# A change to a kernel

A Trainium2 kernel in Tile. Each change is traced through the code before it is run; then its result is given, and at the end why.

## The inputs

From the reference program:

~~~python
D_MODEL = 1024
BATCH = 1
SEQ = 1024
DEPTH = 1
MEM_LEN = 256
DIFF_HEADS = 8
DIFF_HEAD_DIM = 64
DIFF_V_DIM = 2 * DIFF_HEAD_DIM
DIFF_QK_WIDTH = DIFF_HEADS * 2 * DIFF_HEAD_DIM
DIFF_WIDTH = DIFF_HEADS * DIFF_V_DIM
CONV_WIDTH = D_MODEL
CONV_K = 3
MEM_HEADS = 4
MEM_HEAD_DIM = 256
MEM_WIDTH = MEM_HEADS * MEM_HEAD_DIM
N_BRANCH = 3
D_FF = 4 * D_MODEL
Q_BLOCK = 128
NORM_EPS = 1e-6
MASK_VALUE = -1e30
SPLIT_SIZES = (DIFF_QK_WIDTH, DIFF_QK_WIDTH, DIFF_WIDTH, 3 * CONV_WIDTH, MEM_WIDTH, N_BRANCH * D_MODEL)
SPLIT_POINTS = tuple(int(v) for v in np.cumsum(SPLIT_SIZES)[:-1])
PROJ_WIDTH = int(sum(SPLIT_SIZES))
kernel_name = "hybrid_diffattn_shortconv_memxattn_block"
_drawn_inputs = setup_inputs
def setup_inputs(seed: int = 0) -> dict:
    key = jax.random.key(seed)
    ks = jax.random.split(key, 26)
    f32 = jnp.float32
    L = DEPTH
    def nrm(k, shape, scale):
        return jax.random.normal(k, shape, f32) * scale
    def gain(k, shape):
        return 1.0 + 0.05 * jax.random.normal(k, shape, f32)
    return {
        'x': nrm(ks[0], (BATCH, SEQ, D_MODEL), 1.0),
        'mem': nrm(ks[1], (BATCH, MEM_LEN, D_MODEL), 1.0),
        'norm_mix_g': gain(ks[2], (L, D_MODEL)),
        'norm_mem_g': gain(ks[3], (L, D_MODEL)),
        'w_in': nrm(ks[4], (L, D_MODEL, PROJ_WIDTH), D_MODEL ** -0.5),
        'b_gate': nrm(ks[5], (L, N_BRANCH * D_MODEL), 0.1),
        'q_norm_g': gain(ks[6], (L, DIFF_HEAD_DIM)),
        'k_norm_g': gain(ks[7], (L, DIFF_HEAD_DIM)),
        'lam_q1': nrm(ks[8], (L, DIFF_HEAD_DIM), 0.1),
        'lam_k1': nrm(ks[9], (L, DIFF_HEAD_DIM), 0.1),
        'lam_q2': nrm(ks[10], (L, DIFF_HEAD_DIM), 0.1),
        'lam_k2': nrm(ks[11], (L, DIFF_HEAD_DIM), 0.1),
        'subln_g': gain(ks[12], (L, DIFF_V_DIM)),
        'w_attn_o': nrm(ks[13], (L, DIFF_WIDTH, D_MODEL), DIFF_WIDTH ** -0.5),
        'conv_w': nrm(ks[14], (L, CONV_K, CONV_WIDTH), CONV_K ** -0.5),
        'w_conv_o': nrm(ks[15], (L, CONV_WIDTH, D_MODEL), CONV_WIDTH ** -0.5),
        'w_mem_kv': nrm(ks[16], (L, D_MODEL, 2 * MEM_WIDTH), D_MODEL ** -0.5),
        'mq_norm_g': gain(ks[17], (L, MEM_HEAD_DIM)),
        'mk_norm_g': gain(ks[18], (L, MEM_HEAD_DIM)),
        'w_mem_o': nrm(ks[19], (L, MEM_WIDTH, D_MODEL), MEM_WIDTH ** -0.5),
        'w_o': nrm(ks[20], (L, D_MODEL, D_MODEL), D_MODEL ** -0.5),
        'norm_mlp_g': gain(ks[21], (L, D_MODEL)),
        'w_mlp_in': nrm(ks[22], (L, D_MODEL, D_FF), D_MODEL ** -0.5),
        'w_mlp_out': nrm(ks[23], (L, D_FF, D_MODEL), D_FF ** -0.5),
    }
def setup_inputs(seed=0):
    import zlib
    import numpy as np
    out = dict(_drawn_inputs(seed))
    spreads = {}
    factors = {'norm_mem_g': 8.0,
     'k_norm_g': 2.818,
     'lam_k1': 24.24,
     'lam_q2': 8.0,
     'subln_g': 12.867,
     'mq_norm_g': 8.0,
     'mk_norm_g': 8.0,
     'norm_mlp_g': 3.69}
    for name, (base, spread) in spreads.items():
        noise = np.random.default_rng([zlib.crc32(name.encode()), seed]).standard_normal(out[name].shape)
        drawn = base * np.exp(spread * noise) if base else spread * noise
        out[name] = __import__('jax').numpy.asarray(drawn.astype(out[name].dtype))
    for name, factor in factors.items():
        out[name] = (out[name] * factor).astype(out[name].dtype)
    return out
~~~

## The kernel

This version passes the check below. Parts that the changes do not touch are left out, as marked.

~~~python
import math
from contextlib import ExitStack
import concourse.bass as bass
import concourse.tile as tile
from concourse import mybir
from concourse.masks import make_identity
from concourse._compat import with_exitstack
F32 = mybir.dt.float32
F32R = mybir.dt.float32r
BF16 = mybir.dt.bfloat16
AF = mybir.ActivationFunctionType
ALU = mybir.AluOpType
AX = mybir.AxisListType
PSUM = bass.MemoryType.PSUM
DRAM = bass.MemoryType.DRAM
P = 128
D = 1024
S = 1024
NT = S // P
KT = D // P
HEADS = 8
HD = 64
MEM = 256
MH = 4
MHD = 256
DFF = 4096
EPS = 1e-6
MASK = -1e30
BIG = 3.0e38
LAM_INIT = 0.8 - 0.6 * math.exp(-0.3 * 0)
# ... lines 31 to 34 left out
SLOTS = {"s": 22, "m": 8, "fw": 4}
def f(ap):
    return ap.bitcast(F32)
@with_exitstack
def tile_hybrid_block(ctx: ExitStack, tc: tile.TileContext, x, mem, norm_mix_g, norm_mem_g, w_in, b_gate,
                      q_norm_g, k_norm_g, lam_q1, lam_k1, lam_q2, lam_k2, subln_g, w_attn_o, conv_w, w_conv_o,
                      w_mem_kv, mq_norm_g, mk_norm_g, w_mem_o, w_o, norm_mlp_g, w_mlp_in, w_mlp_out, out):
    nc = tc.nc
    V, A, G = nc.vector, nc.scalar, nc.gpsimd
    def after(ins, prev):
        kind = mybir.DependencyInfo(mybir.DependencyClass.NoSync, mybir.DependencyReason.DATA)
        tc.add_manual_dep(ins.ins, prev.ins.name, kind, reason="order")
    class InOrder:
        def __init__(self):
            self.prev = None
        def __call__(self, ins):
            if self.prev is not None:
                after(ins, self.prev)
            self.prev = ins
            return ins
    class T:
        pin = InOrder()
        @classmethod
        def matmul(cls, *a, **kw):
            return cls.pin(nc.tensor.matmul(*a, **kw))
        @classmethod
        def transpose(cls, *a, **kw):
            return cls.pin(nc.tensor.transpose(*a, **kw))
    pin_load = InOrder()
    def load(dst, src):
        return pin_load(nc.sync.dma_start(dst, src))
    def store(dst, src):
        return nc.scalar.dma_start(dst, src)
    x, mem, out = x[0], mem[0], out[0]
    w_in, b_gate, conv_w = w_in[0], b_gate[0], conv_w[0]
    w_attn_o, w_conv_o, w_mem_o, w_o = w_attn_o[0], w_conv_o[0], w_mem_o[0], w_o[0]
    w_mem_kv, w_mlp_in, w_mlp_out = w_mem_kv[0], w_mlp_in[0], w_mlp_out[0]
    const = ctx.enter_context(tc.tile_pool(name="const", bufs=1))
    dram = ctx.enter_context(tc.tile_pool(name="dram", bufs=1, space=DRAM))
    sm = ctx.enter_context(tc.tile_pool(name="sm", bufs=1))
    pool = ctx.enter_context(tc.tile_pool(name="pool", bufs=1))
    psum = ctx.enter_context(tc.tile_pool(name="psum", bufs=2, space=PSUM))
    def slot(name, dtype=F32R, shape=(P, S), tag="s"):
        return pool.tile(list(shape), dtype, tag=tag, bufs=SLOTS[tag], name=name)
    def rowt(name, dtype=F32):
        return pool.tile([P, S], dtype, tag="e", bufs=3, name=name)
    def rawt(name, shape=(P, S)):
        return pool.tile(list(shape), F32, tag="raw", bufs=3, name=name)
    def whs(name):
        return pool.tile([P, 384], F32R, tag="wh", bufs=18, name=name)
    def small(tag, shape, dtype=F32, bufs=2):
        return pool.tile(list(shape), dtype, tag=tag, bufs=bufs, name=tag)
    def ps_mm(n=512):
        return psum.tile([P, n], F32, tag="mm", name="ps_mm")
    def ps_sc(n=S):
        return psum.tile([P, n], F32, tag="sc", name="ps_sc")
    def ps_tr():
        return psum.tile([P, 4, P], F32, tag="tr", name="ps_tr")
    ident = const.tile([P, P], F32, name="ident")
    make_identity(nc, ident)
    mask = const.tile([P, S], BF16, name="mask")
    maskf = small("sq", (P, P))
    G.memset(maskf, 0.0)
    G.affine_select(out=maskf, in_=maskf, compare_op=ALU.is_ge, fill=MASK, base=0, pattern=[[-1, P]],
# ... lines 99 to 101 left out
    mhalf = const.tile([P, 4], F32, name="mhalf")
    G.memset(mhalf, -0.5)
    warm = const.tile([P, 1], F32, name="warm")
    A.activation(warm, mhalf[:, 0:1], AF.Exp)
    def col(name, src, n):
        t = const.tile([P, n], F32, name=name)
        with nc.allow_non_contiguous_dma(reason="small gains"):
            nc.scalar.dma_start(t, src.rearrange("(k p) -> p k", p=P))
        return t
    def row(name, src, n):
        t = const.tile([P, n], F32, name=name)
        nc.scalar.dma_start(t, src.unsqueeze(0).broadcast_to([P, n]))
        return t
    def rstd_of(ss, n, width, tag):
        r = sm.tile([P, width], F32, tag=tag, bufs=3, name="r")
        G.tensor_scalar(r, ss, 1.0 / n, EPS, op0=ALU.mult, op1=ALU.add)
        G.tensor_tensor(out=r, in0=r, in1=mhalf[:, 0:width], op=ALU.pow)
        return r
    turn = [0]
    def split_lo(lo, raw, hi, eng=None):
        turn[0] += 1
        eng = eng or (V if turn[0] % 2 else G)
        eng.tensor_tensor(out=lo, in0=raw, in1=f(hi), op=ALU.subtract)
    def load_w(src, n, kind, eng=None):
        kt = src.shape[0] // P
        per = min((384 if kind == "wh" else S) // n, kt)
        nr = min(S // n, kt)
        sv = src.rearrange("(k p) n -> p k n", p=P)
        his, los = [], []
        for r0 in range(0, kt, nr):
            raw = rawt("raw", (P, nr, n))
            load(raw, sv[:, r0:r0 + nr, :])
            for k0 in range(0, nr, per):
                m = min(per, nr - k0)
                mk = whs if kind == "wh" else (lambda nm: slot(nm, tag=kind))
                hi, lo = (mk(nm)[:, 0:m * n].rearrange("p (k n) -> p k n", n=n) for nm in ("whi", "wlo"))
                for a in range(0, m, max(512 // n, 1)):
                    b = min(m, a + max(512 // n, 1))
                    A.copy(out=hi[:, a:b, :], in_=raw[:, k0 + a:k0 + b, :])
                    split_lo(lo[:, a:b, :], raw[:, k0 + a:k0 + b, :], hi[:, a:b, :], eng)
                for q in range(m):
                    his.append(hi[:, q, :])
                    los.append(lo[:, q, :])
        return his, los
    def mm3_steps(ps, lhs, rhs):
        n = len(lhs[0])
        for k in range(n):
            for i, (a, b) in enumerate(((0, 0), (0, 1), (1, 0))):
                T.matmul(ps, lhsT=lhs[a][k], rhs=rhs[b][k], start=k == 0 and i == 0, stop=k == n - 1 and i == 2)
                yield
    def mm3(ps, lhs, rhs):
        for _ in mm3_steps(ps, lhs, rhs):
            pass
    class ByTok:
        def __init__(self, name):
            self.name, self.z = name, {}
        def alloc(self, hf, tag="s"):
            for c in range(2):
                for kk in range(KT // 2):
                    self.z[c, hf, kk] = slot(f"{self.name}{c}{hf}{kk}", shape=(P, 2, 512), tag=tag)
        def tok(self, t):
            return [[self.z[c, t // 4, k // 2][:, k % 2, (t % 4) * P:(t % 4 + 1) * P] for k in range(KT)]
                    for c in range(2)]
        def half(self, hf):
            return [[self.z[c, hf, k // 2][:, k % 2, :] for k in range(KT)] for c in range(2)]
        def put(self, t, xn, parts=(0, 4)):
            sl = slice((t % 4) * P, (t % 4 + 1) * P)
            for k0 in parts:
                tp = ps_tr()
                for j in range(4):
                    T.transpose(tp[:, j, :], xn[:, (k0 + j) * P:(k0 + j + 1) * P], ident)
                dst = [[self.z[c, t // 4, (k0 + j) // 2][:, :, sl] for c in range(2)] for j in (0, 2)]
                for j in range(2):
                    A.copy(out=dst[j][0], in_=tp[:, 2 * j:2 * j + 2, :])
                for j in range(2):
                    V.tensor_tensor(out=dst[j][1], in0=tp[:, 2 * j:2 * j + 2, :], in1=f(dst[j][0]), op=ALU.subtract)
    class ByChan:
        def __init__(self):
            self.z = [[], []]
        def add(self, name, tags=("s", "s")):
            for c in range(2):
                self.z[c].append(slot(f"{name}{c}", tag=tags[c]))
            return self.z[0][-1], self.z[1][-1]
        def tok(self, t):
            return [[a[:, t * P:(t + 1) * P] for a in z] for z in self.z]
        def half(self, hf):
            return [[a[:, hf * 512:(hf + 1) * 512] for a in z] for z in self.z]
    def norm_rows(xt, g_row, step=D):
        ss = sm.tile([P, 1], F32, tag="ss1", bufs=3, name="ss")
        A.activation(small("osl", (P, S), BF16), xt, AF.Square, accum_out=ss)
        r = rstd_of(ss, D, 1, "r1")
        for n in range(0, D, step):
            a = xt[:, n:n + step]
            V.scalar_tensor_tensor(out=a, in0=a, scalar=r, in1=g_row[:, n:n + step], op0=ALU.mult, op1=ALU.mult)
        return xt
    def gain_row(g):
        t = slot("g_row", F32)
        load(t, g[0].unsqueeze(0).broadcast_to([P, D]))
        return t
    m_dram = dram.tile([KT, P, S], F32, name="m_dram")
    c_dram = dram.tile([KT, P, S], F32, name="c_dram")
    o_dram = dram.tile([KT, P, S], F32, name="o_dram")
    z_dram = dram.tile([3, KT, P, S], F32, name="z_dram")
    memT = [[slot(f"memT{c}{kq}", shape=(P, 4, MEM)) for kq in range(2)] for c in "hl"]
    mts = []
    for t in range(2):
        mts.append(rowt("memt"))
        load(mts[t], mem[t * P:(t + 1) * P, :])
        if t == 0:
            gm_row = gain_row(norm_mem_g)
    units = []
    for m in range(MH):
        units += [w_mem_kv[:, m * MHD:(m + 1) * MHD], w_mem_kv[:, D + m * MHD:D + (m + 1) * MHD]]
    units += [w_in[:, QM0 + m * MHD:QM0 + (m + 1) * MHD] for m in range(MH)]
    def load_unit(i):
        return load_w(units[i], MHD, "fw" if i % 2 else "wh")
    for t in range(2):
        mn = norm_rows(mts[t], gm_row, D // 2)
        if t == 0:
            w = load_unit(0)
        for k0 in range(0, KT, 4):
            tp = ps_tr()
            for j in range(4):
                T.transpose(tp[:, j, :], mn[:, (k0 + j) * P:(k0 + j + 1) * P], ident)
            hi, lo = (memT[c][k0 // 4][:, :, t * P:(t + 1) * P] for c in range(2))
            A.copy(out=hi, in_=tp)
            V.tensor_tensor(out=lo, in0=tp, in1=f(hi), op=ALU.subtract)
    def mem_tok(t):
        return [[memT[c][k // 4][:, k % 4, t * P:(t + 1) * P] for k in range(KT)] for c in range(2)]
    def normed(ps):
        ss = sm.tile([P, 1], F32, tag="ss1", bufs=3, name="ss")
        kn = small("qk", (P, MHD), bufs=3)
        A.activation(kn, ps, AF.Square, accum_out=ss)
        r = rstd_of(ss, MHD, 1, "r1")
        V.tensor_scalar(kn, ps, r, None, op0=ALU.mult)
        return kn
    mg = const.tile([P, 3, 2], F32, name="mg")
    with nc.allow_non_contiguous_dma(reason="small gains"):
        nc.scalar.dma_start(mg[:, 0, :], mq_norm_g[0].rearrange("(k p) -> p k", p=P))
        nc.scalar.dma_start(mg[:, 1, :], mk_norm_g[0].rearrange("(k p) -> p k", p=P))
    V.tensor_tensor(out=mg[:, 2, :], in0=mg[:, 0, :], in1=mg[:, 1, :], op=ALU.mult)
    V.tensor_scalar(mg[:, 2, :], mg[:, 2, :], MHD ** -0.5, None, op0=ALU.mult)
    kT = [[None] * MH, [None] * MH]
    vm = [[None] * MH, [None] * MH]
    hT = ByTok("hT")
    hT.alloc(0)
    hT.alloc(1)
    xns = {}
    def norm_x(t):
        xt = rowt("xt")
        load(xt, x[t * P:(t + 1) * P, :])
        xns[t] = norm_rows(xt, gx_row)
    def put_x(t):
        k0 = put.get(t, 0)
        put[t] = k0 + 4
        hT.put(t, xns[t], (k0,))
    put = {}
    gx_row = gain_row(norm_mix_g)
    norm_x(0)
    for m in range(MH):
        wn = load_unit(2 * m + 1)
        if m % 2 == 0:
            for z in (kT, vm):
                for c in range(2):
                    s_ = slot("kv", shape=(P, 2, 2, MEM), tag="m")
                    z[c][m], z[c][m + 1] = s_[:, 0, :, :], s_[:, 1, :, :]
        kns = []
        for t in range(2):
            ps = ps_sc(MHD)
            mm3(ps, mem_tok(t), w)
            kns.append(normed(ps))
            if m:
                put_x(2 * m - 2 + t)
        norm_x(2 * m + 1)
        w = load_unit(2 * m + 2)
        for t in range(2):
            ps = ps_mm(MHD)
            mm3(ps, mem_tok(t), wn)
            A.copy(out=vm[0][m][:, t, :], in_=ps)
            V.tensor_tensor(out=vm[1][m][:, t, :], in0=ps, in1=f(vm[0][m])[:, t, :], op=ALU.subtract)
            if t == 0:
# ... lines 283 to 298 left out
    def q_proj(i):
        m, t = i // NT, i % NT
        if t == 2 and m + 1 < MH:
            wq[m + 1] = load_unit(2 * MH + m + 1)
        ps = ps_mm(MHD)
        yield from mm3_steps(ps, hT.tok(t), wq[m])
        qns[i] = normed(ps)
    def run(gen, n=None):
        while n is None or n > 0:
            try:
                next(gen)
            except StopIteration:
                return
            if n is not None:
                n -= 1
    qns = {}
    pts = {}
    def mem_av(j):
        m, hf = j // 2, j % 2
        pT = pts.pop(j)
        ps = ps_sc().rearrange("p (d n) -> p d n", d=2)
        for d in range(2):
            mm3(ps[:, d, :], [[vm[c][m][:, i, d * P:(d + 1) * P] for i in range(2)] for c in range(2)],
                [[pT[c][:, i, :] for i in range(2)] for c in range(2)])
        om = slot("om", F32, (P, 2, 512))
        A.copy(out=om, in_=ps)
        store(m_dram[2 * m:2 * m + 2, :, hf * 512:(hf + 1) * 512].rearrange("d p s -> p d s"), om)
    gqk = const.tile([P, 4], F32, name="gqk")
# ... lines 327 to 330 left out
    V.tensor_tensor(out=gqk[:, 2:3], in0=gqk[:, 0:1], in1=gqk[:, 1:2], op=ALU.mult)
# ... lines 332 to 337 left out
    ls = const.tile([P, 4], F32, name="ls")
    lv4 = lv.rearrange("p (a b) d -> p a b d", a=2)
    V.tensor_tensor(out=lw, in0=lv4[:, :, 0, :], in1=lv4[:, :, 1, :], op=ALU.mult)
    V.tensor_reduce(out=ls[:, 0:2], in_=lw, axis=AX.X, op=ALU.add)
    A.activation(ls[:, 2:4], ls[:, 0:2], AF.Exp)
    neglam = const.tile([P, 1], F32, name="neglam")
    V.tensor_tensor(out=neglam, in0=ls[:, 3:4], in1=ls[:, 2:3], op=ALU.subtract)
# ... lines 345 to 348 left out
    cw = const.tile([P, 3, KT], F32, name="cw")
# ... lines 350 to 378 left out
    def gate_unit(c, b):
        z = [None]
        def post(hf, ps):
            if hf == 0:
                z[0] = slot("z", F32)
            A.copy(out=z[0][:, hf * 512:(hf + 1) * 512], in_=ps)
            if hf == 1:
                store(z_dram[b, c], z[0])
        c0 = GATE0 + b * D + c * P
        return w_in[:, c0:c0 + P], post
    def fill_steps():
        us = []
# ... lines 391 to 398 left out
        for i, hf in order:
# ... lines 400 to 406 left out
    mT = ByChan()
# ... lines 408 to 411 left out
        w_src, src = srcs[b]
# ... lines 413 to 417 left out
        for k, hf in [(k, hf) for k in range(KT - 3) for hf in range(2)] + [(k, hf) for hf in range(2) for k in
                                                                           range(KT - 3, KT)]:
# ... lines 420 to 427 left out
    def load_wo(j):
        return load_w(w_o[:, wos[j][0]:wos[j][0] + wos[j][1]], wos[j][1], wos[j][2], V if j == 0 else None)
# ... lines 430 to 459 left out
    def merge_steps():
        for b in (2, 1, 0):
            yield from branch_steps(b)
# ... lines 463 to 465 left out
        for k0 in range(0, KT, 2):
# ... lines 467 to 479 left out
    def qkv(s):
# ... lines 481 to 487 left out
        ps = ps_mm(3 * P)
        mm3(ps, hT.tok(t), hd["w"])
        qk = small("qk", (P, 4, HD), bufs=3)
        A.copy(out=qk, in_=ps[:, 0:2 * P])
        vt = hd["v"][t // 4][:, t % 4, :]
        A.copy(out=vt[:, 0:P], in_=ps[:, 2 * P:3 * P])
        V.tensor_tensor(out=vt[:, P:2 * P], in0=ps[:, 2 * P:3 * P], in1=f(vt)[:, 0:P], op=ALU.subtract)
        sq = small("sq", (P, 4, HD), bufs=2)
        G.tensor_tensor(out=sq, in0=qk, in1=qk, op=ALU.mult)
        ss = sm.tile([P, 4], F32, tag="ss4", bufs=2, name="ss4")
        V.tensor_reduce(out=ss, in_=sq, axis=AX.X, op=ALU.add)
        r = rstd_of(ss, HD, 4, "r4")
        qd = small("qd", (P, 3 * P))
        G.tensor_tensor(out=qd[:, 0:2 * P].rearrange("p (c d) -> p c d", c=4), in0=qk,
                        in1=r.unsqueeze(2).broadcast_to([P, 4, HD]), op=ALU.mult)
        stt[s] = dict(qd=qd)
    def qk_transposes(s):
        h, t = s // NT, s % NT
        st, hd = stt[s], heads[h]
        tp = ps_tr()
# ... lines 508 to 511 left out
        lo, up_ = slice(0, HD), slice(HD, P)
# ... lines 513 to 519 left out
        for c, (a, b) in enumerate(sides):
            for z in (a, b):
                V.scalar_tensor_tensor(out=ql[z, c, :], in0=tp[a, 0, :], scalar=gcol[a, :], in1=f(qh)[a, c, :],
                                       op0=ALU.mult, op1=ALU.subtract)
        st.update(qh=qh, ql=ql)
    def scores(s):
        h, t = s // NT, s % NT
        st, hd = stt[s], heads[h]
        g4, n = t // 4, (t + 1) * P
        es = []
        sums = st["sums"] = sm.tile([P, 4], F32, tag="sums", bufs=4, name="sums")
        negm = sm.tile([P, 2], F32, tag="negm", bufs=2, name="negm")
        scs = [ps_sc(), ps_sc()]
        for i, q in enumerate(("qh", "ql")):
            for c in range(2):
                for g in range(g4 + 1):
                    w = 512 if g < g4 else n - g * 512
                    T.matmul(scs[c][:, g * 512:g * 512 + w], lhsT=st[q][:, c, :], rhs=hd["k"][g][:, c, 0:w],
                             start=i == 0, stop=i == 1)
        for c in range(2):
            sc = scs[c]
            V.tensor_tensor_reduce(out=sc[:, 0:n], in0=sc[:, 0:n], in1=mask[:, S - n:S], scale=-1.0, scalar=BIG,
                                   op0=ALU.add, op1=ALU.min, accum_out=negm[:, c:c + 1])
            e = rowt("e")
            A.activation(e[:, 0:n], sc[:, 0:n], AF.Exp, scale=-1.0, bias=negm[:, c:c + 1],
                         accum_out=sums[:, c:c + 1])
            es.append(e)
        V.reciprocal(sums[:, 2:4], sums[:, 0:2])
        ratio = sm.tile([P, 1], F32, tag="ratio", bufs=2, name="ratio")
        V.scalar_tensor_tensor(out=ratio, in0=sums[:, 3:4], scalar=sums[:, 0:1], in1=neglam, op0=ALU.mult,
                               op1=ALU.mult)
        for g in range(g4 + 1):
            sl = slice(g * 512, min(n, (g + 1) * 512))
            V.scalar_tensor_tensor(out=es[0][:, sl], in0=es[1][:, sl], scalar=ratio, in1=es[0][:, sl],
                                   op0=ALU.mult, op1=ALU.add)
        st["e"] = es[0]
    def a_transposes(s):
        t = s % NT
        st = stt[s]
        st["a"] = []
        for g in range(t // 4 + 1):
            nb = min(4, t + 1 - 4 * g)
            tp = ps_tr()
            for j in range(nb):
                T.transpose(tp[:, j, :], st["e"][:, g * 512 + j * P:g * 512 + (j + 1) * P], ident)
            a = slot("aT", shape=(P, 2, 4, P))
            A.copy(out=a[:, 0, 0:nb, :], in_=tp[:, 0:nb, :])
            V.tensor_tensor(out=a[:, 1, 0:nb, :], in0=tp[:, 0:nb, :], in1=f(a)[:, 0, 0:nb, :], op=ALU.subtract)
            st["a"].append(a)
    def values(s):
        h, t = s // NT, s % NT
        st, hd = stt[s], heads[h]
        av = ps_tr()
        for j in range(t + 1):
            for i in range(2):
                T.matmul(av[:, 0:2, :].rearrange("p c n -> p (c n)"), lhsT=st["a"][j // 4][:, i, j % 4, :],
                         rhs=hd["v"][j // 4][:, j % 4, :], start=j == 0 and i == 0, stop=j == t and i == 1)
        o = small("o", (P, P))
        r0 = st["sums"][:, 2:3]
        A.activation(o, av[:, 0, :], AF.Copy, scale=r0)
        V.scalar_tensor_tensor(out=o, in0=av[:, 1, :], scalar=r0, in1=o, op0=ALU.mult, op1=ALU.add)
        ss = sm.tile([P, 1], F32, tag="ss1", bufs=3, name="ss")
        A.activation(av[:, 2, :], o, AF.Square, accum_out=ss)
        r = rstd_of(ss, P, 1, "r1")
        V.tensor_scalar(o, o, r, None, op0=ALU.mult)
        st["o"] = o
    osl = [None]
    def o_out(s):
        h, t = s // NT, s % NT
        tp = ps_tr()
        T.transpose(tp[:, 0, :], stt.pop(s)["o"], ident)
        if t % 4 == 0:
            osl[0] = small("osl", (P, 512))
        A.activation(osl[0][:, (t % 4) * P:(t % 4 + 1) * P], tp[:, 0, :], AF.Copy, scale=sg)
        if t % 4 == 3:
            store(o_dram[h, :, (t // 4) * 512:(t // 4 + 1) * 512], osl[0])
    def chain(*gens):
        for g in gens:
            yield from g
    stream = chain(fill_steps(), merge_steps())
    for i in range(2):
        steps = q_proj(i)
        run(steps, 12)
        if i == 0:
            put_x(6)
        run(steps)
        put_x(7)
    ps_ = {}
    def p_transposes(i):
        tt = i % 4
        if tt == 0:
            pts[i // 4] = [slot("pT", shape=(P, 2, 512)) for _ in range(2)]
        pT = pts[i // 4]
        p_ = ps_.pop(i)
        tp = ps_tr()
        for d in range(2):
            T.transpose(tp[:, d, :], p_[:, d * P:(d + 1) * P], ident)
        sl = slice(tt * P, (tt + 1) * P)
        A.copy(out=pT[0][:, :, sl], in_=tp[:, 0:2, :])
        V.tensor_tensor(out=pT[1][:, :, sl], in0=tp[:, 0:2, :], in1=f(pT[0])[:, :, sl], op=ALU.subtract)
    for i in range(nq):
        m, t = i // NT, i % NT
        tp = ps_tr()
        qn = qns.pop(i)
        for d in range(2):
            T.transpose(tp[:, d, :], qn[:, d * P:(d + 1) * P], ident)
        qT = [small(tag, (P, 2, P), F32R) for tag in ("qh", "ql")]
        A.copy(out=qT[0], in_=tp[:, 0:2, :])
        V.tensor_tensor(out=qT[1], in0=tp[:, 0:2, :], in1=f(qT[0]), op=ALU.subtract)
        if i == nq - 2:
            nxt = iter(())
            qkv(0)
        else:
            nxt = q_proj(i + 2) if i + 2 < nq else stream
        run(nxt, 14)
        sc = ps_sc(MEM)
        mm3(sc, [[qT[c][:, d, :] for d in range(2)] for c in range(2)],
            [[kT[c][m][:, d, :] for d in range(2)] for c in range(2)])
        negm = sm.tile([P, 1], F32, tag="negm1", bufs=2, name="negm")
        V.tensor_reduce(out=negm, in_=sc, axis=AX.X, op=ALU.max, negate=True)
        sums = sm.tile([P, 2], F32, tag="sums1", bufs=3, name="sums")
        p_ = ps_[i] = small("sq", (P, MEM))
        A.activation(p_, sc, AF.Exp, bias=negm, accum_out=sums[:, 0:1])
        V.reciprocal(sums[:, 1:2], sums[:, 0:1])
        V.tensor_scalar(p_, p_, sums[:, 1:2], None, op0=ALU.mult)
        if i:
            p_transposes(i - 1)
        run(nxt, 11 if i < nq - 2 else 10)
        if i and i % 4 == 0:
            mem_av(i // 4 - 1)
    ns = HEADS * NT
    for s in range(ns):
        if s == 0:
            fill = (16, 8, 8, 1)
        elif s == ns - 1:
            fill = (10, 40, 10, 8)
        else:
            fill = (17, 7, 8, 4)
        qk_transposes(s)
        run(stream, fill[0])
        if s == 0:
            p_transposes(nq - 1)
        scores(s)
        if s == ns - 1:
            prep(2)
        if s:
            o_out(s - 1)
        if s + 1 < ns:
            qkv(s + 1)
        run(stream, fill[1])
        if s == 0:
            mem_av(2 * MH - 1)
        a_transposes(s)
        run(stream, fill[2])
        values(s)
        run(stream, fill[3])
    run(stream, 24)
    o_out(ns - 1)
    run(stream)
    acc = [slot(f"acc{t}", F32) for t in range(NT)]
    h2 = ByTok("h2")
    sums2 = const.tile([P, NT, 3], F32, name="sums2")
    g2_row = gain_row(norm_mlp_g)
    def x2_norm(t):
        ss = sm.tile([P, 1], F32, tag="ss1", bufs=3, name="ss")
        V.tensor_reduce(out=ss, in_=sums2[:, t, :], axis=AX.X, op=ALU.add)
        r = rstd_of(ss, D, 1, "r1")
        xn = xns[t] = rowt("xn")
        V.scalar_tensor_tensor(out=xn, in0=acc[t], scalar=r, in1=g2_row, op0=ALU.mult, op1=ALU.mult)
    us = {}
    w1 = {}
    NB = DFF // 256
    def load_w1(j):
        if j < 2 * NB:
            w1[j] = load_w(w_mlp_in[:, j * P:(j + 1) * P], P, "wh")
    w = ready.pop("wo")
    for j, (c0, n, _) in enumerate(wos):
        for t in range(NT):
            if t == 1 and j < 2:
                wn = load_wo(j + 1)
            xs = small("qd", (P, n))
            load(xs, x[t * P:(t + 1) * P, c0:c0 + n])
            ps = ps_mm(n)
            steps = mm3_steps(ps, mT.tok(t), w)
            if j == 2 and 2 <= t < 6:
                for k0 in (0, 4):
                    run(steps, 10)
                    h2.put(t - 2, xns[t - 2], (k0,))
            run(steps)
            a = acc[t][:, c0:c0 + n]
            V.tensor_tensor(out=a, in0=ps, in1=xs, op=ALU.add)
            A.activation(xs, a, AF.Square, accum_out=sums2[:, t, j:j + 1])
            if j == 2:
                if t == 0:
                    h2.alloc(0)
                if t == 6:
                    load_w1(0)
                x2_norm(t)
        w = wn
    def up(j, hf):
        run(up_steps(j, hf))
    def up_steps(j, hf):
        if hf == 0:
            us[j] = [slot(f"u{c}") for c in "hl"]
        sl = slice(hf * 512, (hf + 1) * 512)
        ps = ps_mm()
        yield from mm3_steps(ps, w1[j], h2.half(hf))
        r = small("osl", (P, 512))
        A.activation(r, ps, AF.Relu)
        G.tensor_tensor(out=r, in0=r, in1=r, op=ALU.mult)
        A.copy(out=us[j][0][:, sl], in_=r)
        V.tensor_tensor(out=us[j][1][:, sl], in0=r, in1=f(us[j][0])[:, sl], op=ALU.subtract)
    load_w1(1)
    h2.alloc(1, "m")
    steps = chain(up_steps(0, 0), up_steps(1, 0))
    for t in range(4, NT):
        for k0 in (0, 4):
            run(steps, 6)
            h2.put(t, xns[t], (k0,))
    run(steps)
    up(0, 1)
    load_w1(2)
    w2 = load_w(w_mlp_out[0:256, :], S, "fw")
    up(1, 1)
    for b in range(NB):
        if b:
            up(2 * b + 1, 0)
            up(2 * b + 1, 1)
        load_w1(2 * b + 3)
        if b + 1 < NB:
            up(2 * b + 2, 0)
            up(2 * b + 2, 1)
            load_w1(2 * b + 4)
        for t in range(NT):
            lhs = [[us[2 * b + i][c][:, t * P:(t + 1) * P] for i in range(2)] for c in range(2)]
            if b < NB - 1:
                ps = ps_sc()
                for sl in (slice(0, 512), slice(512, S)):
                    mm3(ps[:, sl], lhs, [[a[:, sl] for a in z] for z in w2])
                V.tensor_tensor(out=acc[t], in0=ps, in1=acc[t], op=ALU.add)
                continue
            cuts = (0, 512, S) if t < NT - 1 else (0, 512, 768, S)
            for n, sl in enumerate(slice(*c) for c in zip(cuts, cuts[1:])):
                ps = (ps_sc if n % 2 else ps_mm)(sl.stop - sl.start)
                mm3(ps, lhs, [[a[:, sl] for a in z] for z in w2])
                V.tensor_tensor(out=acc[t][:, sl], in0=ps, in1=acc[t][:, sl], op=ALU.add)
                store(out[t * P:(t + 1) * P, sl], acc[t][:, sl])
        if b + 1 < NB:
            w2 = load_w(w_mlp_out[(b + 1) * 256:(b + 2) * 256, :], S, "fw")
_INS = ["x", "mem", "norm_mix_g", "norm_mem_g", "w_in", "b_gate", "q_norm_g", "k_norm_g", "lam_q1", "lam_k1",
        "lam_q2", "lam_k2", "subln_g", "w_attn_o", "conv_w", "w_conv_o", "w_mem_kv", "mq_norm_g", "mk_norm_g",
        "w_mem_o", "w_o", "norm_mlp_g", "w_mlp_in", "w_mlp_out"]
_OUTS = [((1, 1024, 1024), "float32")]
def kernel(**inputs):
    import numpy as _np
    import concourse.bacc as _bacc
    import concourse.tile as _tile
    from concourse import mybir as _mybir
    from concourse.bass_utils import run_bass_kernel_spmd as _run
    nc = _bacc.Bacc("TRN2", target_bir_lowering=False, num_devices=1)
    arrays, args = {}, []
    for name in _INS:
        a = _np.ascontiguousarray(inputs[name])
        arrays[f"in_{name}_dram"] = a
        args.append(nc.dram_tensor(f"in_{name}_dram", a.shape, _mybir.dt.from_np(a.dtype), kind="ExternalInput").ap())
    for i, (shape, dtype) in enumerate(_OUTS):
        dt = _mybir.dt.from_np(_np.dtype(dtype))
        args.append(nc.dram_tensor(f"out_{i}_dram", shape, dt, kind="ExternalOutput").ap())
    with _tile.TileContext(nc, schedule_with_timeline_sim=True) as tc:
        tile_hybrid_block(tc, *args)
    r = _run(nc, [arrays], core_ids=[0])
    got = tuple(r.results[0][f"out_{i}_dram"] for i in range(len(_OUTS)))
    return got[0]
~~~

## The check

Each version is built for the chip and then run in the instruction-level simulator with its race detector on. The run must end, and the outputs must be finite and agree with the reference within bounds. A version can fail by a data race, a semaphore race, a deadlock, NaN or inf, wrong values, a read of memory that it has not written, or a refusal by the build. The simulator fills memory that was never written with NaN and refuses most reads of bytes that still belong to an earlier tile. Tile gives a tile its slot at its first write; tiles of one tag take their slots in the order in which the code first writes them, while other ready work may be reordered; a deadlock over slots is found when the kernel is built.

## Change 1, to the kernel above

~~~diff
--- before.py
+++ after.py
@@ -72,8 +72,9 @@
     const = ctx.enter_context(tc.tile_pool(name="const", bufs=1))
     dram = ctx.enter_context(tc.tile_pool(name="dram", bufs=1, space=DRAM))
     sm = ctx.enter_context(tc.tile_pool(name="sm", bufs=1))
-    pool = ctx.enter_context(tc.tile_pool(name="pool", bufs=1))
-    psum = ctx.enter_context(tc.tile_pool(name="psum", bufs=2, space=PSUM))
+    old = ctx.enter_context(ExitStack())
+    pool = old.enter_context(tc.tile_pool(name="pool", bufs=1))
+    psum = old.enter_context(tc.tile_pool(name="psum", bufs=2, space=PSUM))
     def slot(name, dtype=F32R, shape=(P, S), tag="s"):
         return pool.tile(list(shape), dtype, tag=tag, bufs=SLOTS[tag], name=name)
     def rowt(name, dtype=F32):
@@ -202,6 +203,9 @@
     c_dram = dram.tile([KT, P, S], F32, name="c_dram")
     o_dram = dram.tile([KT, P, S], F32, name="o_dram")
     z_dram = dram.tile([3, KT, P, S], F32, name="z_dram")
+    NG = DFF // 512
+    sw1_dram = dram.tile([NG, P, 4, 4, 256], F32, name="sw1_dram")
+    sw2_dram = dram.tile([NG, P, 4, 2, 512], F32, name="sw2_dram")
     memT = [[slot(f"memT{c}{kq}", shape=(P, 4, MEM)) for kq in range(2)] for c in "hl"]
     mts = []
     for t in range(2):
@@ -593,6 +597,37 @@
         A.activation(osl[0][:, (t % 4) * P:(t % 4 + 1) * P], tp[:, 0, :], AF.Copy, scale=sg)
         if t % 4 == 3:
             store(o_dram[h, :, (t // 4) * 512:(t // 4 + 1) * 512], osl[0])
+    def sub_(out, a, b):
+        G.tensor_tensor(out=out, in0=a, in1=b, op=ALU.subtract)
+    def sum_jobs():
+        w1b = w_mlp_in.rearrange("(h k p) (c g n) -> h k p c g n", h=2, k=4, p=P, c=2, n=256)
+        w2b = w_mlp_out.rearrange("(h g j p) (d m n) -> h g j p d m n", h=2, j=2, p=P, d=2, n=256)
+        for g in range(NG):
+            for k in range(4):
+                z = rawt("sumw", (P, 2, 2, 256))
+                for h in range(2):
+                    load(z[:, h], w1b[h, k, :, :, g, :])
+                a11, a21, a12, a22 = z[:, 0, 0], z[:, 0, 1], z[:, 1, 0], z[:, 1, 1]
+                G.tensor_tensor(out=a22, in0=a21, in1=a22, op=ALU.add)
+                sub_(a21, a11, a21)
+                sub_(a11, a22, a11)
+                sub_(a12, a12, a11)
+                G.dma_start(sw1_dram[g, :, :, k, :], z.rearrange("p a b n -> p (a b) n"))
+                yield
+        for g in range(NG):
+            for j in range(2):
+                for m in range(2):
+                    z = rawt("sumw", (P, 2, 2, 256))
+                    for h in range(2):
+                        load(z[:, h], w2b[h, g, j, :, :, m, :])
+                    b11, b12, b21, b22 = z[:, 0, 0], z[:, 0, 1], z[:, 1, 0], z[:, 1, 1]
+                    sub_(b11, b12, b11)
+                    sub_(b12, b22, b12)
+                    sub_(b22, b22, b11)
+                    sub_(b21, b21, b22)
+                    G.dma_start(sw2_dram[g, :, :, j, m * 256:(m + 1) * 256], z.rearrange("p a b n -> p (a b) n"))
+                    yield
+    jobs = sum_jobs()
     def chain(*gens):
         for g in gens:
             yield from g
@@ -670,28 +705,27 @@
         if s == 0:
             mem_av(2 * MH - 1)
         a_transposes(s)
+        run(jobs, 1)
         run(stream, fill[2])
         values(s)
         run(stream, fill[3])
     run(stream, 24)
     o_out(ns - 1)
+    run(jobs)
     run(stream)
+    x2_dram = dram.tile([NT, P, S], F32, name="x2_dram")
+    xn_dram = dram.tile([NT, P, S], F32, name="xn_dram")
     acc = [slot(f"acc{t}", F32) for t in range(NT)]
-    h2 = ByTok("h2")
     sums2 = const.tile([P, NT, 3], F32, name="sums2")
     g2_row = gain_row(norm_mlp_g)
     def x2_norm(t):
         ss = sm.tile([P, 1], F32, tag="ss1", bufs=3, name="ss")
         V.tensor_reduce(out=ss, in_=sums2[:, t, :], axis=AX.X, op=ALU.add)
         r = rstd_of(ss, D, 1, "r1")
-        xn = xns[t] = rowt("xn")
+        xn = rowt("xn")
         V.scalar_tensor_tensor(out=xn, in0=acc[t], scalar=r, in1=g2_row, op0=ALU.mult, op1=ALU.mult)
-    us = {}
-    w1 = {}
-    NB = DFF // 256
-    def load_w1(j):
-        if j < 2 * NB:
-            w1[j] = load_w(w_mlp_in[:, j * P:(j + 1) * P], P, "wh")
+        G.dma_start(xn_dram[t], xn)
+        G.dma_start(x2_dram[t], acc[t])
     w = ready.pop("wo")
     for j, (c0, n, _) in enumerate(wos):
         for t in range(NT):
@@ -700,72 +734,232 @@
             xs = small("qd", (P, n))
             load(xs, x[t * P:(t + 1) * P, c0:c0 + n])
             ps = ps_mm(n)
-            steps = mm3_steps(ps, mT.tok(t), w)
-            if j == 2 and 2 <= t < 6:
-                for k0 in (0, 4):
-                    run(steps, 10)
-                    h2.put(t - 2, xns[t - 2], (k0,))
-            run(steps)
+            mm3(ps, mT.tok(t), w)
             a = acc[t][:, c0:c0 + n]
             V.tensor_tensor(out=a, in0=ps, in1=xs, op=ALU.add)
             A.activation(xs, a, AF.Square, accum_out=sums2[:, t, j:j + 1])
             if j == 2:
-                if t == 0:
-                    h2.alloc(0)
-                if t == 6:
-                    load_w1(0)
                 x2_norm(t)
         w = wn
-    def up(j, hf):
-        run(up_steps(j, hf))
-    def up_steps(j, hf):
-        if hf == 0:
-            us[j] = [slot(f"u{c}") for c in "hl"]
-        sl = slice(hf * 512, (hf + 1) * 512)
-        ps = ps_mm()
-        yield from mm3_steps(ps, w1[j], h2.half(hf))
-        r = small("osl", (P, 512))
-        A.activation(r, ps, AF.Relu)
-        G.tensor_tensor(out=r, in0=r, in1=r, op=ALU.mult)
-        A.copy(out=us[j][0][:, sl], in_=r)
-        V.tensor_tensor(out=us[j][1][:, sl], in0=r, in1=f(us[j][0])[:, sl], op=ALU.subtract)
-    load_w1(1)
-    h2.alloc(1, "m")
-    steps = chain(up_steps(0, 0), up_steps(1, 0))
-    for t in range(4, NT):
-        for k0 in (0, 4):
-            run(steps, 6)
-            h2.put(t, xns[t], (k0,))
-    run(steps)
-    up(0, 1)
-    load_w1(2)
-    w2 = load_w(w_mlp_out[0:256, :], S, "fw")
-    up(1, 1)
-    for b in range(NB):
-        if b:
-            up(2 * b + 1, 0)
-            up(2 * b + 1, 1)
-        load_w1(2 * b + 3)
-        if b + 1 < NB:
-            up(2 * b + 2, 0)
-            up(2 * b + 2, 1)
-            load_w1(2 * b + 4)
-        for t in range(NT):
-            lhs = [[us[2 * b + i][c][:, t * P:(t + 1) * P] for i in range(2)] for c in range(2)]
-            if b < NB - 1:
-                ps = ps_sc()
-                for sl in (slice(0, 512), slice(512, S)):
-                    mm3(ps[:, sl], lhs, [[a[:, sl] for a in z] for z in w2])
-                V.tensor_tensor(out=acc[t], in0=ps, in1=acc[t], op=ALU.add)
-                continue
-            cuts = (0, 512, S) if t < NT - 1 else (0, 512, 768, S)
-            for n, sl in enumerate(slice(*c) for c in zip(cuts, cuts[1:])):
-                ps = (ps_sc if n % 2 else ps_mm)(sl.stop - sl.start)
-                mm3(ps, lhs, [[a[:, sl] for a in z] for z in w2])
-                V.tensor_tensor(out=acc[t][:, sl], in0=ps, in1=acc[t][:, sl], op=ALU.add)
-                store(out[t * P:(t + 1) * P, sl], acc[t][:, sl])
-        if b + 1 < NB:
-            w2 = load_w(w_mlp_out[(b + 1) * 256:(b + 2) * 256, :], S, "fw")
+    old.close()
+    ORDER = (1, 2, 6, 5, 7, 4, 3)
+    u_dram = dram.tile([8, NG, P, 2, 512], F32, name="u_dram")
+    def sub(eng, out, a, b):
+        eng.tensor_tensor(out=out, in0=a, in1=b, op=ALU.subtract)
+    def add(eng, out, a, b):
+        eng.tensor_tensor(out=out, in0=a, in1=b, op=ALU.add)
+    def split(hl, raw, eng):
+        A.copy(out=hl[:, 0], in_=raw)
+        sub(eng, hl[:, 1], raw, f(hl)[:, 0])
+    xp = ctx.enter_context(tc.tile_pool(name="xp", bufs=1, reuse_waits="tile"))
+    bp = ctx.enter_context(tc.tile_pool(name="bp", bufs=1, space=PSUM, reuse_waits="tile"))
+    def banks(tag):
+        return bp.tile([P, 2, 512], F32, tag=tag, bufs=2, name=tag)
+    def x8(name, shape):
+        return xp.tile([P, *shape], F32R, tag="x", bufs=14, name=name)
+    def wpair(name, n):
+        return xp.tile([P, 2, 1024 // n, n], F32R, tag="wop", bufs=3, name=name)
+    def raw4(name, n):
+        return xp.tile([P, 1024 // n, n], F32, tag="wraw", bufs=4, name=name)
+    def blk(name, tag):
+        return xp.tile([P, 2, 512], F32, tag=tag, bufs={"sn": 4, "c": 6, "t": 3}[tag], name=name)
+    w1v = w_mlp_in.rearrange("(h k p) (c g n) -> h c g p k n", h=2, k=4, p=P, c=2, n=256)
+    seq1 = [(g, i) for g in range(NG) for i in ORDER]
+    seq1[0:14] = [(0, 1), (0, 2), (1, 1), (1, 2)] + [(0, i) for i in ORDER[2:]] + [(1, i) for i in ORDER[2:]]
+    R1, W1 = {}, {}
+    def load1(n):
+        if n < len(seq1):
+            g, i = seq1[n]
+            r = R1[n] = raw4("w1raw", 256)
+            if i in (1, 2, 4):
+                h, c = {1: (0, 0), 2: (1, 0), 4: (1, 1)}[i]
+                load(r, w1v[h, c, g])
+            else:
+                load(r, sw1_dram[g, :, {6: 0, 7: 1, 3: 2, 5: 3}[i]])
+    def split1(n):
+        if n < len(seq1):
+            t = W1[n] = wpair("w1", 256)
+            split(t, R1.pop(n), V)
+    X = {}
+    def alloc_x(*ks):
+        for i in ks:
+            X[i] = [x8(f"x{i}{c}", (4, 512)) for c in "hl"]
+    def put(i, t, src):
+        hi, lo = (z[:, :, (t % 4) * P:(t % 4 + 1) * P] for z in X[i])
+        A.copy(out=hi, in_=src)
+        sub(V, lo, src, f(hi))
+    rows = {}
+    def load_rows(t):
+        r = rows[t] = blk("xr", "sn")
+        load(r.rearrange("p h n -> p (h n)"), xn_dram[t])
+    def tps(a, b, key):
+        tp = banks(key).rearrange("p h (k n) -> p h k n", k=4)
+        for h, src in enumerate((a, b)):
+            if src is not None:
+                for k in range(4):
+                    T.transpose(tp[:, h, k, :], src[:, k * P:(k + 1) * P], ident)
+        return tp
+    def first_half(t):
+        r = rows.pop(t)
+        tp = tps(r[:, 0], r[:, 1], "X" if t % 2 else "Z")
+        put(1, t, tp[:, 0])
+        put(2, t, tp[:, 1])
+    def second_half(t):
+        ra, rb = rows.pop(t - 4), rows.pop(t)
+        tt, tu = blk("tt", "t"), blk("tu", "t")
+        sub(G, tt[:, 0], rb[:, 0], ra[:, 0])
+        sub(G, tt[:, 1], rb[:, 1], tt[:, 0])
+        tp = tps(tt[:, 1], tt[:, 0], "Z")
+        put(6, t, tp[:, 0])
+        put(5, t, tp[:, 1])
+        sub(G, tu[:, 0], rb[:, 1], rb[:, 0])
+        sub(G, tu[:, 1], ra[:, 1], tt[:, 1])
+        tp = tps(tu[:, 0], tu[:, 1], "Z")
+        put(7, t, tp[:, 0])
+        put(4, t, tp[:, 1])
+        tp = tps(rb[:, 1], None, "Z")
+        put(3, t, tp[:, 0])
+    B = {}
+    def out1(g, name, src, addend=None):
+        t = B[g, name] = blk(name, "c")
+        if addend is None:
+            A.activation(t, src, AF.Relu)
+            V.tensor_tensor(out=t, in0=t, in1=t, op=ALU.mult)
+        else:
+            add(V, t, src, addend)
+            V.scalar_tensor_tensor(out=t, in0=t, scalar=0.0, in1=t, op0=ALU.max, op1=ALU.mult)
+    def put_u(i, g, t):
+        G.dma_start(u_dram[i, g], t)
+    ps1 = {}
+    def up(n):
+        g, i = seq1[n]
+        key = "X" if i in (1, 6, 7, 4) else "Z"
+        if i in (1, 2, 5):
+            ps1[g, key] = banks(key)
+        ps = ps1[g, key]
+        w = W1.pop(n)
+        for j in range(2):
+            for k in range(4):
+                for q, (a, b) in enumerate(((0, 0), (0, 1), (1, 0))):
+                    T.matmul(ps[:, j, :], lhsT=w[:, a, k, j * P:(j + 1) * P], rhs=X[i][b][:, k, :],
+                             start=i in (1, 2, 5) and k == 0 and q == 0, stop=k == 3 and q == 2,
+                             skip_group_check=True)
+        if i in (1, 6, 7):
+            s = B[g, "s", i] = blk("snap", "sn")
+            A.copy(out=s, in_=ps)
+        if i == 2:
+            out1(g, "c11", ps, B.pop((g, "s", 1)))
+            put_u(1, g, B[g, "c11"])
+        if i == 7:
+            out1(g, "c22", ps1[g, "Z"], B.pop((g, "s", 7)))
+            put_u(4, g, B[g, "c22"])
+        if i == 4:
+            out1(g, "c21", ps)
+            put_u(2, g, B[g, "c21"])
+        if i == 3:
+            out1(g, "c12", ps, B.pop((g, "s", 6)))
+            c11, c12, c21, c22 = (B.pop((g, c)) for c in ("c11", "c12", "c21", "c22"))
+            add(V, c22, c12, c22)
+            sub(V, c12, c11, c12)
+            sub(V, c11, c22, c11)
+            sub(V, c21, c21, c11)
+            for k, t in ((5, c22), (7, c12), (6, c11), (3, c21)):
+                put_u(k, g, t)
+    for t in range(4):
+        load_rows(t)
+    for n in range(4):
+        load1(n)
+    alloc_x(1, 2)
+    split1(0)
+    for t in range(4):
+        first_half(t)
+    split1(1)
+    alloc_x(6, 5, 7, 4, 3)
+    for n in range(len(seq1)):
+        load1(n + 4)
+        split1(n + 2)
+        if n < 4:
+            load_rows(n)
+            load_rows(4 + n)
+        up(n)
+        if n < 4:
+            second_half(4 + n)
+    w2v = w_mlp_out.rearrange("(h g j p) (d n) -> h d g p j n", h=2, j=2, p=P, d=2)
+    seq2 = [(i, g) for i in ORDER for g in range(NG)]
+    R2, O2 = {}, {}
+    def load2(n):
+        if n < len(seq2):
+            i, g = seq2[n]
+            u, w = blk("uraw", "c"), raw4("w2raw", 512)
+            R2[n] = u, w
+            load(u, u_dram[i, g])
+            if i in (1, 2, 3):
+                h, d = {1: (0, 0), 2: (1, 0), 3: (1, 1)}[i]
+                load(w, w2v[h, d, g])
+            else:
+                load(w, sw2_dram[g, :, {5: 0, 7: 1, 4: 2, 6: 3}[i]])
+    def split2(n):
+        if n < len(seq2):
+            u, w = R2.pop(n)
+            O2[n] = x8("u", (2, 2, 512)), x8("w2", (2, 2, 512))
+            split(O2[n][0], u, V)
+            split(O2[n][1], w, V)
+    xq = {}
+    def load_xr(th, d):
+        for jj in range(2):
+            t = xq[th, d, jj] = blk("xq", "t")
+            load(t, x2_dram[th * 4 + 2 * jj:th * 4 + 2 * jj + 2, :, d * 512:(d + 1) * 512].rearrange("t p n -> p t n"))
+    def put_out(th, d, jj, t, js=(0, 1)):
+        for j in js:
+            r = (th * 4 + 2 * jj + j) * P
+            nc.sync.dma_start(out[r:r + P, d * 512:(d + 1) * 512], t[:, j, :])
+    ps2, sn = {}, {}
+    with tc.high_priority(offset=200):
+        for n in range(2):
+            load2(n)
+        split2(0)
+    split2(1)
+    load2(2)
+    for n, (i, g) in enumerate(seq2):
+        load2(n + 3)
+        split2(n + 2)
+        key = "X" if i in (1, 6, 7, 4) else "Z"
+        if g == 0 and i in (1, 2, 5):
+            ps2[key] = [banks(key) for _ in range(2)]
+        ps = ps2[key]
+        u, w = O2.pop(n)
+        for m in range(4):
+            for k in range(2):
+                for q, (a, b) in enumerate(((0, 0), (0, 1), (1, 0))):
+                    T.matmul(ps[m // 2][:, m % 2, :], lhsT=u[:, a, k, m * P:(m + 1) * P], rhs=w[:, b, k, :],
+                             start=i in (1, 2, 5) and g == 0 and k == 0 and q == 0,
+                             stop=g == NG - 1 and k == 1 and q == 2, skip_group_check=True)
+            if i == 3 and g == NG - 1:
+                t = sn[6][m // 2]
+                add(V, t[:, m % 2, :], ps[m // 2][:, m % 2, :], t[:, m % 2, :])
+                put_out(0, 1, m // 2, t, (m % 2,))
+        if g < NG - 1:
+            continue
+        if i in (1, 6, 7):
+            sn[i] = []
+            load_xr(*{1: (0, 0), 6: (0, 1), 7: (1, 1)}[i])
+            for jj in range(2):
+                t = blk("snap2", "sn")
+                A.copy(out=t, in_=ps[jj])
+                sn[i].append(t)
+                add(V if i == 7 else G, t, t, xq.pop((*{1: (0, 0), 6: (0, 1), 7: (1, 1)}[i], jj)))
+        if i in (2, 7):
+            k, th, d = (1, 0, 0) if i == 2 else (7, 1, 1)
+            for jj in range(2):
+                t = sn[k][jj]
+                add(V, t, ps2["Z"][jj], t)
+                put_out(th, d, jj, t)
+        if i == 4:
+            load_xr(1, 0)
+            for jj in range(2):
+                t = xq.pop((1, 0, jj))
+                add(V, t, ps[jj], t)
+                put_out(1, 0, jj, t)
 _INS = ["x", "mem", "norm_mix_g", "norm_mem_g", "w_in", "b_gate", "q_norm_g", "k_norm_g", "lam_q1", "lam_k1",
         "lam_q2", "lam_k2", "subln_g", "w_attn_o", "conv_w", "w_conv_o", "w_mem_kv", "mq_norm_g", "mk_norm_g",
         "w_mem_o", "w_o", "norm_mlp_g", "w_mlp_in", "w_mlp_out"]
~~~

### Trace

**1. Hunks in order.**
- Pools: `pool` and `psum` move into `old`, a stack that can be closed early.
- DRAM: `sw1_dram` and `sw2_dram` are added.
- `sum_jobs`: uses tag `raw` (3 slots), SP loads, GpSimd arithmetic and GpSimd stores.
- Main loop: `run(jobs, 1)` per `s`, then `run(jobs)`.
- Tail: `h2`, `us` and `w1` go; `x2_norm` stores `xn` and `acc` to DRAM.
- `old.close()`; `xp` takes tags `x` 14, `wop` 3, `wraw` 4, `sn` 4, `c` 6, `t` 3; `bp` takes `X` and `Z`, 2 each of two banks.
- The MLP becomes two seven-product block multiplications through `u_dram`.

**2. Space.** New SBUF pool: `x` 14×8192 = 114688; `wop` 3×8192 = 24576; `wraw` 4×4096 = 16384; `sn` 16384; `c` 24576; `t` 12288. The sum is 208896 bytes, 204 KiB. The old pool's printed tags: `s` 90112, `m` 32768, `fw` 16384, `e` 12288, `raw` 12288, `wh` 27648, `sq` 2048, `osl` 4096, `qk` 3072, `qd` 3072, `qh` and `ql` 4096, `o` 1024, together 208896. `const` and `sm` are open on both sides with the same tiles, so the new total does not exceed the old one, which fits. PSUM: 2×2 + 2×2 = 8 banks, exactly full, after the old 2 + 4 + 2 are closed. No failure here.

**3. Jobs: count and algebra.** 8×4 + 8×2×2 = 64 yields, and `ns` is 64; `run(jobs)` ends the generator. For W1 as A = W1ᵀ, `z[:, h, c]`: `a22` = A21+A22 = S1, `a21` = A11−A21 = S3, `a11` = S1−A11 = S2, `a12` = A12−S2 = S4. Stored order is S2, S3, S4, S1; `{6: 0, 7: 1, 3: 2, 5: 3}` matches the products S2T2, S3T3, S4B22, S1T1. For W2: `b11` = T1, `b12` = B22−B12 = T3, `b22` = B22−T1 = T2, `b21` = B21−T2 = −T4; `{5: 0, 7: 1, 4: 2, 6: 3}` matches. Each in-place operand is read for the last time in its original form before being replaced. All operands are SBUF, as GpSimd needs.

**4. Can a job jam tag `raw`?** Each `z` is two loads, four GpSimd operations and one store, with no yield in between. `load_w` likewise reads its raw tile at once. The earlier release therefore precedes the later first write in program order. Whether left-out code holds `raw` tiles across a yield is not visible (branch_steps, load_head, prep); no conclusion is taken from it.

**5. Names.** Is `put` broken? `put = {}` serves `put_x`, last called before the main loop in `put_x(7)`; `def put` comes much later. `ByTok.put` is an attribute. `xns[t]` is no longer read in the tail. `sub`, `add`, `split` and `X` replace nothing printed that is used later. This closes.

**6. Rows through DRAM.** `x2_norm` runs for t = 0..7 at j = 2, after the last column piece of `acc[t]`, and stores both tiles whole. `load_rows(t)` reads `xn_dram[t]`, a Tile DRAM tile, so the read follows the write's completion through Tile's semaphore. The Trainium skill's DMA page says queue placement orders nothing and only the full semaphore does; Tile makes that wait, since the tensors are pool tiles. The stores of `xn` and `acc` also hold their slots until finished.

**7. X operands.** `rows` [P,2,512] splits D into halves. First half: X1 = B11, X2 = B21 for tokens 0..511. Second half, t = 4 with rows 0 and 4: `tt0` = B12−B11 = T1, `tt1` = B22−T1 = T2, put as X6 = T2, X5 = T1; `tu0` = T3 to X7; `tu1` = B21−T2 = −T4 to X4; X3 = B22. In `tps(rb[:, 1], None, "Z")` bank h = 1 is unwritten, but only `tp[:, 0]` is read. `put` reads one PSUM operand per VectorE instruction.

**8. Are X3..X7 complete when used?** `seq1[0:14]` is replaced by 4+5+5 = 14 entries. Trips n = 0..3 use i = 1, 2 only; `second_half(7)` is at n = 3; n = 4 is (0, 6). Complete.

**9. First product banks.** `ps[:, j, :]` is one 2 KiB bank. The start flag falls on k = 0, q = 0 for each j, at i in (1, 2, 5). X therefore gathers P1, +P6, +P7, −P4; Z holds P2, then, in fresh banks, P5 and +P3. The Trainium skill on PSUM says a later write without `first_mm` adds where the bits are set, that `last_mm` clears nothing, and that a synchronised mid-group read is allowed. The snapshot `A.copy(out=s, in_=ps)` lies between groups and Tile orders it both ways. Transposes use other Z or X tiles, never a bank of a live group. c11 = P1+P2, c22 = U3+P5, c21 = U3−P4, c12 = U2+P5+P3: correct.

**10. Slots in phase one.** X: g = 0 and g = 1 occupy both; g = 2 waits for the read at (0, 4), which is earlier. `sn`: rows 0, 4, then snapshot (0, 1); row 5's load needs row 0 or 4 released by `second_half(4)`, earlier in program order. n = 2: rows 2, 6 and snapshot (1, 1), four at most with releases behind. `c`: c11 of g = 1 plus four of g = 0 is five of six. `wop`: n, n+1, n+2 are three. `wraw`: n+2..n+4, three of four. No cycle.

**11. Squared ReLU and u sums.** `max(t,0)*t` equals relu². Then c22 := S1, c12 := c11−c12 = S3, c11 := S1−c11 = S2, c21 := c21−S2 = S4, stored as 5, 7, 6, 3. The earlier stores 1, 4, 2 hold the untouched values, and the in-place updates wait for those DMA reads under Tile. Here A12 = c21ᵀ and A21 = c12ᵀ, which matches tokens by features.

**12. Phase two.** u feature order h, g, j, p equals W2's `(h g j p)`. `x8` of (2,2,512) is 8 KiB, the tag's size; 14 slots are full with X, and slot 15 waits for X1's last use at g = 7, which precedes. Does `high_priority` jam? Two `uraw` plus four `c` tiles make six; loads stay in `pin_load` order; the split can get a slot only on X1's release. No cycle results.

**13. Outputs.** The start is at g = 0, k = 0, q = 0 per m, one bank each. Snapshot 1 + x(0,0) + Z; snapshot 6 + x(0,1) + final Z per m; snapshot 7 + x(1,1) + P5; X after 4 + x(1,0). These four `put_out` quadrants cover the output once. The final trip (3, 7) adds after each m's last matmul. `t`: two residual tiles at a time of three; `sn`: sn[1] ends at i = 2, so 6 and 7 fill four. GpSimd adds touch only SBUF snapshots and residual tiles.

**14. Accuracy.** The hi/lo three-product scheme is kept; block sums are in fp32 and cancel only moderately, with values of order a few times the operands. A large error is not seen.

**15. Weighing.** No fault was met. The riskiest access is the new pools on the old bytes after `old.close()`, with `reuse_waits="tile"`; its waits are Tile's, and the old tiles' last uses all precede in program order. Next is accumulation continuing after a snapshot, closed by `start=i in (1, 2, 5)`. The remaining doubt is unseen `raw` use and builder options. The forecast is a pass.

Verdict before the run: it passes the check (chance of passing: 82 in 100).

### Result

The version passed the check.

## Why change 1 passed

A near version deadlocked:

~~~text
DeadlockException: Deadlock detected!
Tile X_17276 (needed by I-17277, InstMatmult from kernel.py::62) is waiting for a slot of tag 'X' (without tag= or offset=, a tile's tag is its name) of pool 'bp' (bufs=2); all of that tag's slots are held by X_17041, X_17179.
Tile w1_17375 (needed by I-17376, InstTensorCopy from kernel.py::752) is waiting for a slot of tag 'wop' of pool 'xp' (bufs=4); all of that tag's slots are held by w1_17176, w1_17244, w1_17314, w1_17345.
Tile w1raw_17441 (needed by I-17442, InstDMACopy from kernel.py::65) is waiting for a slot of tag 'wraw' of pool 'xp' (bufs=4); all of that tag's slots are held by w1raw_17312, w1raw_17343, w1raw_17373, w1raw_17408.
[cut]
~~~

From that version to this one (the hunks that bear on the fault; 9 others are left out):

~~~diff
--- before.py
+++ after.py
@@ -785,47 +784,43 @@
     def alloc_x(*ks):
         for i in ks:
-            X[i] = [pair(f"x{i}{kk}", 512) for kk in range(2)]
-    def put(i, t, src, eng):
-        cols = slice((t % 4) * P, (t % 4 + 1) * P)
-        for kk in range(2):
-            split(X[i][kk][:, :, :, cols], src[:, 2 * kk:2 * kk + 2, :], eng)
+            X[i] = [x8(f"x{i}{c}", (4, 512)) for c in "hl"]
+    def put(i, t, src):
+        hi, lo = (z[:, :, (t % 4) * P:(t % 4 + 1) * P] for z in X[i])
+        A.copy(out=hi, in_=src)
+        sub(V, lo, src, f(hi))
     rows = {}
     def load_rows(t):
-        rows[t] = blk("xr").rearrange("p h n -> p (h n)")
-        load(rows[t], xn_dram[t])
-    def tps(t):
-        tp = banks("X" if t % 2 else "Z").rearrange("p h (k n) -> p h k n", k=4)
-        for h in range(2):
-            for k in range(4):
-                T.transpose(tp[:, h, k, :], rows[t][:, h * 512 + k * P:h * 512 + (k + 1) * P], ident)
+        r = rows[t] = blk("xr", "sn")
+        load(r.rearrange("p h n -> p (h n)"), xn_dram[t])
+    def tps(a, b, key):
+        tp = banks(key).rearrange("p h (k n) -> p h k n", k=4)
+        for h, src in enumerate((a, b)):
+            if src is not None:
+                for k in range(4):
+                    T.transpose(tp[:, h, k, :], src[:, k * P:(k + 1) * P], ident)
         return tp
-    def kn(a):
-        return a.rearrange("p (k n) -> p k n", k=4)
-    r1 = {}
     def first_half(t):
-        tp = tps(t)
-        put(1, t, tp[:, 0], V)
-        put(2, t, tp[:, 1], V)
-        r1[t] = blk("r1")
-        A.copy(out=r1[t].rearrange("p h (k n) -> p h k n", k=4), in_=tp)
+        r = rows.pop(t)
+        tp = tps(r[:, 0], r[:, 1], "X" if t % 2 else "Z")
+        put(1, t, tp[:, 0])
+        put(2, t, tp[:, 1])
     def second_half(t):
-        tp = tps(t)
-        ra = r1.pop(t - 4)
-        tt, tu = blk("tt"), blk("tu")
-        t1, t2, t3, t4 = kn(tt[:, 0]), kn(tt[:, 1]), kn(tu[:, 0]), kn(tu[:, 1])
-        b12, b22 = tp[:, 0], tp[:, 1]
-        A.copy(out=t3, in_=b12)
-        sub(V, t1, b12, kn(ra[:, 0]))
-        sub(V, t2, b22, t1)
-        put(6, t, t2, V)
-        sub(V, t3, b22, t3)
-        put(3, t, b22, V)
-        put(5, t, t1, V)
-        put(7, t, t3, V)
-        sub(V, t4, kn(ra[:, 1]), t2)
-        put(4, t, t4, V)
+        ra, rb = rows.pop(t - 4), rows.pop(t)
+        tt, tu = blk("tt", "t"), blk("tu", "t")
+        sub(G, tt[:, 0], rb[:, 0], ra[:, 0])
+        sub(G, tt[:, 1], rb[:, 1], tt[:, 0])
+        tp = tps(tt[:, 1], tt[:, 0], "Z")
+        put(6, t, tp[:, 0])
+        put(5, t, tp[:, 1])
+        sub(G, tu[:, 0], rb[:, 1], rb[:, 0])
+        sub(G, tu[:, 1], ra[:, 1], tt[:, 1])
+        tp = tps(tu[:, 0], tu[:, 1], "Z")
+        put(7, t, tp[:, 0])
+        put(4, t, tp[:, 1])
+        tp = tps(rb[:, 1], None, "Z")
+        put(3, t, tp[:, 0])
     B = {}
     def out1(g, name, src, addend=None):
-        t = B[g, name] = blk(name)
+        t = B[g, name] = blk(name, "c")
         if addend is None:
             A.activation(t, src, AF.Relu)
~~~

The place most likely to break was the two-slot PSUM tag `X` during the first four trips. `up(0)`, for (0, 1), opens an X accumulator kept until (0, 4) at n = 7. `up(2)`, for (1, 1), opens a second, kept until (1, 4) at n = 12. From n = 2 both slots are taken.

The near version's `second_half` called `tps(t)`, whose `banks("X" if t % 2 else "Z")` gave t = 7 an X tile at n = 3. Those transposes needed a slot freed only by later matmuls, which `T.pin` puts behind them and which read the operands they were to produce. That is a cycle.

The message fits: two `X` holders, and an `InstMatmult` from `kernel.py::62`. The load is at 65, and `T.transpose` returns three lines above `load`'s return. That X_17041 and X_17179 are the g = 0 and g = 1 accumulators is likely; the message does not name them. The `wop` and `wraw` waits are likely backlog.

The passing version passes `"Z"` in all three `tps` calls of `second_half`. At n = 1 and n = 3 Z's accumulator is read by `out1` first, and each transpose tile is freed by its `put` copies. `first_half` still uses X, but before any group opens. The rule comes from the code and the stated slot order.

The trace in hindsight. Step 10 decided it: it counted "g = 0 and g = 1 occupy both" X slots and found no cycle, but did not say which key the `second_half` transposes take between them. Step 7 quotes `tps(rb[:, 1], None, "Z")` only for its unwritten bank, so one of the three calls that prevent the deadlock was read but not credited.

The recount agrees: 208896 bytes on both sides, 64 jobs, 14 reordered entries.

Steps 4 and 6 lean on left-out lines (other `raw` users, the contents of `wos`); step 14 on accuracy was an estimate. The pass settles these, and `reuse_waits="tile"`, for the simulator; a chip was not run.

To carry over. When short-lived transpose tiles share a PSUM tag with accumulators held across several in-order matmul groups, count the live accumulators at each transpose and check that a slot is free or is freed without waiting for later tensor work.
